# A change to a kernel

A Trainium2 kernel in raw Bass. Each change is traced through the code before it is run; then its result is given, and at the end why.

## The inputs

From the reference program:

~~~python
D_MODEL = 1024
BATCH = 1
SEQ = 2048
DEPTH = 1
MLA_HEADS = 8
MLA_Q_RANK = 256
MLA_KV_RANK = 128
MLA_NOPE_DIM = 64
MLA_ROPE_DIM = 32
MLA_QK_DIM = MLA_NOPE_DIM + MLA_ROPE_DIM
MLA_V_DIM = 64
MLA_WIDTH = MLA_HEADS * MLA_V_DIM
DSA_HEADS = 8
DSA_KV_HEADS = 2
DSA_HEAD_DIM = 64
DSA_WIDTH = DSA_HEADS * DSA_HEAD_DIM
DSA_ROT_DIM = DSA_HEAD_DIM // 4
IDX_HEADS = 8
IDX_DIM = 32
IDX_ROT_DIM = IDX_DIM // 4
INDEX_TOPK_MAX = 256
ROPE_THETA = 500000.0
Q_BLOCK = 128
NORM_EPS = 1e-6
IN_SPLITS = (
    MLA_Q_RANK, MLA_KV_RANK, MLA_ROPE_DIM, MLA_WIDTH,
    DSA_HEADS * DSA_HEAD_DIM, DSA_KV_HEADS * DSA_HEAD_DIM,
    DSA_KV_HEADS * DSA_HEAD_DIM, DSA_WIDTH,
    IDX_HEADS * IDX_DIM, IDX_DIM, IDX_HEADS,
    D_MODEL, D_MODEL,
)
D_IN = sum(IN_SPLITS)
N_MIXERS = 4
EPS = 1e-6
NEG = -1e30
BIG = 1e30
T5_BUCKETS = 32
T5_MAX_DIST = 128
ATTN_HEADS = 16
HEAD_DIM = D_MODEL // ATTN_HEADS
KV_HEADS = 4
GQA = ATTN_HEADS // KV_HEADS
SWA_WINDOW = 128
RWKV_HEAD = 64
def setup_inputs(seed=0):
    out = dict(first_inputs(seed))
    for name, value in second_inputs(seed + 1).items():
        if name != "x":
            out[name + "_2"] = value
    return out
def setup_inputs(seed=0):
    import zlib
    import numpy as np
    out = dict(_drawn_inputs(seed))
    spreads = {}
    factors = {'norm_gain': 8.0,
     'b_merge': 8.0,
     'mla_q_norm': 8.0,
     'mla_kv_norm': 8.0,
     'mla_q_gain': 8.0,
     'mla_k_gain': 8.0,
     'dsa_q_gain': 8.0,
     'dsa_k_gain': 8.0,
     'norm_g_2': 5.798,
     'a_sinks_2': 64.0}
    for name, (base, spread) in spreads.items():
        noise = np.random.default_rng([zlib.crc32(name.encode()), seed]).standard_normal(out[name].shape)
        drawn = base * np.exp(spread * noise) if base else spread * noise
        out[name] = __import__('jax').numpy.asarray(drawn.astype(out[name].dtype))
    for name, factor in factors.items():
        out[name] = (out[name] * factor).astype(out[name].dtype)
    return out
~~~

## The kernel

This version passes the check below. Parts that the changes do not touch are left out, as marked.

~~~python
import math
from contextlib import ExitStack
import numpy as np
import concourse.bass as bass
from concourse import mybir
from concourse.alu_op_type import AluOpType as ALU
F32 = mybir.dt.float32
F32R = mybir.dt.float32r
BF16 = mybir.dt.bfloat16
I32 = mybir.dt.int32
ACT = mybir.ActivationFunctionType
AX = mybir.AxisListType
P = 128
T = 2048
NT = T // P
D = 1024
KD = D // P
# ... lines 18 to 20 left out
H = 8
QK, NOPE, ROPE_M = 96, 64, 32
HD = 64
KV = 2
# ... lines 25 to 36 left out
class Sems:
    def __init__(self, nc):
        self.nc, self.live = nc, []
    def __call__(self, name, count=None):
        if count is None:
            self.live.append(self.nc.alloc_semaphore(name=name))
            return self.live[-1]
        return [self(f"{name}{i}") for i in range(count)]
    def end_stage(self):
        self.nc.clear_and_free_semaphores(self.live)
        self.nc.all_engine_barrier()
        self.live = []
class Space:
    def __init__(self, nc, *ranges):
        self.nc, self.ranges = nc, [list(r) for r in ranges]
    def __call__(self, name, shape, dtype=F32):
        size = -(-math.prod(shape[1:]) * (2 if dtype == BF16 else 4) // 32) * 32
        for r in self.ranges:
            if r[1] - r[0] >= size:
                r[0] += size
                return self.nc.alloc_sbuf_tensor_at(name, shape, dtype, offset=r[0] - size)
        raise ValueError(f"no room for {name}")
# ... lines 59 to 91 left out
def stage_front(nc, sem, ident, a, h_dram, qkT, qbT, kbT, qiT, kiT, va, vb, wi, bias):
# ... lines 93 to 96 left out
    S = 4
    stores_of = lambda z: 96 if BLOCKS[z % 6] == 5 else 32
    stored_until = lambda z: sum(stores_of(y) for y in range(z % S, z, S))
    with ExitStack() as c:
        sb = lambda n, s, d=F32: c.enter_context(nc.sbuf_tensor(f"b_{n}", s, d))
# ... lines 102 to 119 left out
        junk = sb("junk", [P, D], BF16)
# ... lines 121 to 129 left out
        ss, ms, sd, rs = (sb(n, [P, NT]) for n in ("ss", "ms", "sd", "rs"))
# ... lines 131 to 139 left out
        raw = [qk[:].rearrange("p a n -> p (a n)")[:, x * D:(x + 1) * D] for x in range(3)] + [
            sq[:, x * D:(x + 1) * D] for x in range(2)]
        slots = len(raw)
# ... lines 143 to 148 left out
        w_in = sem("b_w_in", n_raw)
        x_in, h_stored = sem("b_x_in", 2), sem("b_h_stored", 2)
# ... lines 151 to 162 left out
        rows = lambda t: slice(t * P, (t + 1) * P)
# ... lines 164 to 184 left out
        def _(sp):
            def load_x(t):
                if t >= 2:
                    is_turned(sp, ("X", t - 2, 1))
                sp.dma_start(xt[:, t % 2], a["x"][0][rows(t), :]).then_inc(x_in[t % 2], 16)
# ... lines 190 to 194 left out
            def store_turned(t, b):
                z = place(t, b)
                free(sp, ("B", t, b))
                for half, src in ((0, th), (1, tl)):
# ... lines 199 to 203 left out
                    elif b == 4:
                        sp.dma_start(qbT[half, :, :, rows(t)].rearrange("j p t -> p j t"), x).then_inc(done, 16)
                    else:
                        sp.dma_start(kbT[half, :, rows(t)], x[:, 0]).then_inc(done, 16)
                        sp.dma_start(qiT[half, :, :, rows(t)].rearrange("j p t -> p j t"),
                                     x[:, 1:3]).then_inc(done, 16)
                        sp.dma_start(kiT[half, :, rows(t)], x[0:IDX, 3]).then_inc(done, 16)
            load_x(0)
            sp.dma_start(gain[:], a["norm_gain_p"]).then_inc(gain_in, 16)
            for n in range(n_w):
                if n >= slots:
                    sp.wait_ge(w_lo, 2 * (n - slots) + 2)
                sp.dma_start(raw[n % slots], a["w_front_p"][n]).then_inc(w_in[n], 16)
# ... lines 217 to 222 left out
            for n in range(n_w, n_raw):
                sp.wait_ge(w_lo, 2 * (n - slots) + 2)
                k = n - n_w
                if k < 2:
                    sp.dma_start(raw[n % slots][:, 0:H * QK], a["mla_w_uq"][0][rows(k), :]).then_inc(w_in[n], 16)
                else:
                    sp.dma_start(raw[n % slots], a["mla_w_ukv"][0]).then_inc(w_in[n], 16)
# ... lines 230 to 245 left out
        def _(act):
            def square_x(t):
                act.wait_ge(x_in[t % 2], 16 * (t // 2 + 1))
# ... lines 249 to 355 left out
            def round_part(x):
                for k in range(KD):
                    n = (x * KD + k) // 2
                    act.wait_ge(w_in[n], 16)
                    nc.scalar.activation(wh[x][:, k], raw_of(x, k), ACT.Copy).then_inc(w_hi, 1)
            def round_up():
                act.wait_ge(const_in, 16 * 5)
                for n in range(n_w, n_raw):
                    act.wait_ge(w_in[n], 16)
# ... lines 365 to 526 left out
        def _(pool):
# ... lines 528 to 555 left out
            def sign_tables():
                pool.wait_ge(trig_r, 2)
                for rd, f0 in FREQS:
                    h = rd // 2
                    for half in range(2):
                        at = slice(2 * f0 + half * h, 2 * f0 + half * h + h)
                        g.tensor_copy(cos2[:, :, at], red[:, 0, :, f0:f0 + h])
                        last = g.tensor_scalar(sin2[:, :, at], red[:, 1, :, f0:f0 + h],
# ... lines 564 to 586 left out
            def gains(t):
# ... lines 588 to 594 left out
                for n, (h0, h1) in enumerate(((0, H), (H, H + KV))):
# ... lines 596 to 601 left out
            g.memset(ident[:], 0.0)
            pool.drain()
            g.affine_select(out=ident[:], in_=ident[:], compare_op=ALU.not_equal, fill=1.0, base=0,
# ... lines 605 to 621 left out
        def _(pe):
            def turn(use):
# ... lines 624 to 642 left out
                for x, (r0, src) in enumerate(blocks):
                    last = nc.tensor.transpose(p_t[0:r0, r % 3, x * P:(x + 1) * P], src, ident[:])
# ... lines 645 to 666 left out
            def up_project(t, u):
# ... lines 668 to 680 left out
                if u < 2:
                    s = slice(4 * QK * u, 4 * QK * (u + 1))
# ... lines 683 to 685 left out
                else:
                    s = slice(GT * (u - 2), GT * (u - 1))
# ... lines 688 to 703 left out
class Attention:
# ... lines 705 to 723 left out
    def sync_unit(self, sp, n): ...
# ... lines 725 to 727 left out
def schedule(units, behind, lead, output_late, batched):
    steps, late = [], []
    blocks = 0
    for n in range(len(units) + behind):
        m = n - behind
        s_steps = []
        if n < len(units):
            for s in range(4):
                keys = units[n]["keys"][s]
                for c, k0 in enumerate(range(0, keys, GT)):
                    s_steps.append(("S", n, s, c, k0, min(GT, keys - k0), k0 + GT >= keys))
        b_steps = [("B", m, i, j, s0) for i, (j, s0) in enumerate(units[m]["blocks"])] + [("V", m)] if m >= 0 else []
# ... lines 740 to 766 left out
def stage_attention(nc, sem, tag, ident, layer):
    units = layer.units
    R, S = layer.depth, layer.split_ring
    steps = schedule(units, R - 1, layer.lead, layer.output_late,
                     layer.batched)
    n_b = [sum(len(u["blocks"]) for u in units[:n]) for n in range(len(units) + 1)]
    A = layer.score_banks
    B = 6 - A
    ring = lambda n, place: (n_b[n] + n + place) % B
    n_sub = lambda n, s: 4 * n + s
    with ExitStack() as c:
        sb = lambda n, s, d=F32: c.enter_context(nc.sbuf_tensor(f"{tag}_{n}", s, d))
# ... lines 779 to 781 left out
        shift = sb("shift", [P, R, 4])
        th = sb("th", [P, S, GT], F32R)
        tl = sb("tl", [P, S, GT], F32R)
        sums = sb("sums", [P, R, 4])
        inv = sb("inv", [P, 2, 4])
        spread = sb("spread", [P, 2, GT])
        halves = sb("halves", [P, 2, GT])
        lower = sb("lower", [HD, GT])
        ot = sb("ot", [HD, 2, GT])
        p_s = c.enter_context(nc.psum_tensor(f"{tag}_p_s", [P, A, GT], F32))
        p_t = c.enter_context(nc.psum_tensor(f"{tag}_p_t", [P, B, GT], F32))
        p_o = c.enter_context(nc.psum_tensor(f"{tag}_p_o", [P, 2, GT], F32))
        scored, moved, shifted, exped, turned, hi_done, lo_done, multiplied, inverted, inv_turned, spread_done, weighed, out_done = (
            sem(f"{tag}_{n}") for n in ("scored", "moved", "shifted", "exped", "turned", "hi_done",
                                        "lo_done", "multiplied", "inverted", "inv_turned", "spread_done",
                                        "weighed", "out_done"))
        stored, lowered = sem(f"{tag}_stored", 2), sem(f"{tag}_lowered")
# ... lines 799 to 805 stand in the diff
            ahead = layer.ahead
            for n in range(ahead):
                layer.load(sp, n)
            for n in range(len(units)):
                if n + ahead < len(units):
                    layer.load(sp, n + ahead)
                if n >= 1:
                    sp.wait_ge(out_done, n)
                    sp.dma_start(layer.store(n - 1), ot[:, (n - 1) % 2]).then_inc(stored[(n - 1) % 2], 16)
                layer.sync_unit(sp, n)
            n = len(units) - 1
            sp.wait_ge(out_done, n + 1)
            sp.dma_start(layer.store(n), ot[:, n % 2]).then_inc(stored[n % 2], 16)
            for p in range(2):
                sp.wait_ge(stored[p], 16 * len(range(p, len(units), 2)))
            layer.sync_end(sp)
        @block.tensor
        def _(pe):
# ... lines 824 to 826 left out
            def multiply():
                n, place, j, s0 = behind.pop(0)
                b = n_b[n] + place
# ... lines 830 to 837 left out
                if layer.packed:
                    nc.tensor.matmul(out, v, hi, start=place == 0, stop=False)
                    pe.wait_ge(lo_done, b + 1)
                    nc.tensor.matmul(out, v, lo, start=False, stop=last).then_inc(multiplied, 1)
                else:
                    nc.tensor.matmul(out[0:HD], v[:, 0:HD], hi, start=place == 0, stop=False)
                    nc.tensor.matmul(out[0:HD], v[:, HD:P], hi, start=False, stop=False)
                    pe.wait_ge(lo_done, b + 1)
                    nc.tensor.matmul(out[0:HD], v[:, 0:HD], lo, start=False, stop=last)\
                        .then_inc(multiplied, 1)
            def wait_bank(n, place):
                r = n_b[n] + n + place - B
                if r < 0:
                    return
                m = max(x for x in range(n + 1) if n_b[x] + x <= r)
                if r - n_b[m] - m == len(units[m]["blocks"]):
                    pe.wait_ge(spread_done, m + 1)
                else:
                    pe.wait_ge(lo_done, r - m + 1)
            for step in steps:
# ... lines 858 to 865 left out
                elif step[0] == "B":
# ... lines 867 to 870 left out
                    for s in range(s0, 4):
                        last = nc.tensor.transpose(p_t[:, ring(n, place), s * P:(s + 1) * P],
                                                   probs[:, n % R, s, j * P:(j + 1) * P], ident[:])
# ... lines 874 to 877 left out
                elif step[0] == "V":
# ... lines 879 to 882 left out
                    for s in range(4):
                        last = nc.tensor.transpose(p_t[:, ring(n, place), s * P:(s + 1) * P],
                                                   inv[:, n % 2, s:s + 1].broadcast_to([P, P]), ident[:])
# ... lines 886 to 889 left out
        def _(dve):
            layer.dve_start(dve)
            i = 0
            for step in steps:
                if step[0] == "S":
                    _, n, s, ch, k0, w, last = step
                    if ch == 0:
                        layer.wait_bias(dve, n, s)
                        if n >= R and s == 0:
                            dve.wait_ge(turned, n_b[n - R + 1])
# ... lines 900 to 924 left out
                elif step[0] == "B":
                    _, n, place, j, s0 = step
                    b = n_b[n] + place
# ... lines 928 to 930 left out
                    nc.vector.tensor_tensor(tl[:, b % S, s0 * P:GT], p_t[:, ring(n, place), s0 * P:GT],
                                            th[:, b % S, s0 * P:GT].bitcast(F32),
                                            ALU.subtract).then_inc(lo_done, 1)
# ... lines 934 to 939 left out
                elif step[0] == "O":
                    n = step[1]
                    dve.wait_ge(multiplied, n_b[n + 1])
                    dve.wait_ge(spread_done, n + 1)
                    if not layer.packed:
                        if n >= 2:
                            dve.wait_ge(stored[n % 2], 16 * (n // 2))
# ... lines 947 to 954 left out
        def _(act):
            layer.act_start(act)
            for step in steps:
# ... lines 958 to 966 left out
                elif step[0] == "B":
                    _, n, place, j, s0 = step
                    b = n_b[n] + place
# ... lines 970 to 982 left out
        def _(pool):
            layer.pool_start(pool)
            for n in range(len(units)):
                layer.pool_unit(pool, n)
                if layer.packed:
# ... lines 988 to 992 left out
                    if n >= 2:
                        pool.wait_ge(stored[n % 2], 16 * (n // 2))
                    nc.gpsimd.tensor_tensor(ot[:, n % 2], halves[0:HD, n % 2], lower[:],
                                            ALU.add).then_inc(out_done, 1)
class Mla(Attention):
    scale = QK ** -0.5
    def __init__(self, qkT, va, oT, bias_job):
        self.qkT, self.va, self.oT, self.bias_job = qkT, va, oT, bias_job
        self.of = [(h, NG - 1 - g if h % 2 else g) for h in range(H) for g in range(NG)]
        self.units = [dict(keys=[P * (NG * g + s + 1) for s in range(4)],
                           blocks=[(j, max(0, j - 4 * g)) for j in range(4 * g + 4)])
                      for _, g in self.of]
    def setup(self, nc, sem, ident, ctx, sems):
        sb = lambda n, s, d=F32: ctx.enter_context(nc.sbuf_tensor(f"mla_{n}", s, d))
        self.nc, self.sems = nc, sems
# ... lines 1008 to 1025 left out
    def sync_unit(self, sp, n):
        if n % NG == 2 and n // NG < self.bias_job.pieces:
            self.bias_job.store(sp, n // NG)
    def sync_end(self, sp):
        self.bias_job.finish(sp)
    def load(self, sp, n):
        h, g = n // NG, n % NG
        p = h % 2
        if h == 0:
            at, blocks = slice(g * GT, (g + 1) * GT), slice(4 * g, 4 * g + 4)
            done = self.first_in[g]
        elif g == 0:
            at, blocks, done = slice(0, T), slice(0, NT), self.in_[p]
        else:
            return
        if h >= 2 and g == 0:
            sp.wait_ge(self.sems["multiplied"], self.sems["n_b"][NG * (h - 1)])
        for half in range(2):
            sp.dma_start(self.q[half][:, p, at].bitcast(F32), self.qkT[half, h, :, at]).then_inc(done, 16)
            sp.dma_start(self.k[half][:, p, at].bitcast(F32), self.qkT[half, H + h, :, at]).then_inc(done, 16)
        sp.dma_start(self.v[:, p, blocks].bitcast(F32),
                     self.va[at, h * P:(h + 1) * P].rearrange("(j p) d -> p j d", p=P)).then_inc(done, 16)
# ... lines 1048 to 1078 left out
def index_steps(tiles, chunks):
# ... lines 1080 to 1083 left out
    steps, given = [("W", 0), ("W", 1)], 0
    def give(count):
        nonlocal given
        for _ in range(min(count, total - given)):
# ... lines 1088 to 1096 left out
        before, after = tiles[n - 1] if n else None, tiles[n - 2] if n >= 2 else None
# ... lines 1098 to 1120 left out
def stage_index(nc, sem, ident, qiT, kiT, wi, mask, h_dram, w_in, b_merge, gates):
    with ExitStack() as c:
        sb = lambda n, s, d=F32: c.enter_context(nc.sbuf_tensor(f"i_{n}", s, d))
# ... lines 1124 to 1157 left out
        k_in, stored, bias_in, w_loaded, w_hi, w_split, filled, evacuated = (
            sem(f"i_{n}") for n in ("k_in", "stored", "bias_in", "w_loaded", "w_hi", "w_split", "filled",
# ... lines 1160 to 1177 left out
        def _(sp):
            def load(n):
# ... lines 1180 to 1182 left out
                sp.dma_start(ws[:], w_in[:, c0:c0 + P].rearrange("(k p) n -> p k n", p=P)).then_inc(w_loaded, 16)
# ... lines 1184 to 1186 left out
            for g in range(NG):
                s = slice(4 * g, 4 * g + 4)
# ... lines 1189 to 1193 left out
            for u in range(NG * len(wanted)):
# ... lines 1195 to 1199 left out
                sp.dma_start(gates[row:row + P, g * GT:(g + 1) * GT], ob[:, u % 2]).then_inc(g_stored[u % 2], 16)
# ... lines 1201 to 1203 left out
        def _(pe):
            pe.wait_ge(k_in, 80)
            n = 0
            for step in steps:
# ... lines 1208 to 1219 left out
                elif step[0] == "R":
                    pe.wait_ge(counted, step[1] - tiles[0] + 1)
                    nc.tensor.transpose(p_l[0:1, 0:P], left[:], ident[:]).then_inc(turned, 1)
                elif step[0] == "G":
# ... lines 1224 to 1230 left out
                    s = slice(4 * g, 4 * g + 4)
# ... lines 1232 to 1277 left out
        def _(pool):
# ... lines 1279 to 1290 left out
            def fix(t):
# ... lines 1292 to 1294 left out
                else:
                    if t >= 1:
                        pool.wait_ge(stored, 16 * t)
# ... lines 1298 to 1303 left out
                pool.dma_start(mask[t * P:(t + 1) * P, 0:keys], bias[:, 0:keys]).then_inc(stored, 16)
# ... lines 1305 to 1310 left out
            def halve(t, i):
# ... lines 1312 to 1315 left out
                at = less[:, t % 2:t % 2 + 1]
                nc.gpsimd.tensor_scalar(at, side[:], widths[:, t % 2, i:i + 1], at, ALU.mult,
# ... lines 1318 to 1333 left out
            pool.wait_ge(stored, 16 * NT)
        @block.vector
        def _(dve):
# ... lines 1337 to 1341 left out
            for step in steps:
# ... lines 1343 to 1378 left out
                elif step[0] == "T":
                    above_mid = bias[:, 0:keys]
                    dve.wait_ge(stored, 16 * t)
# ... lines 1382 to 1425 left out
class Dsa(Attention):
    scale = HD ** -0.5
    def __init__(self, qbT, kbT, vb, mask, oT):
        self.qbT, self.kbT, self.vb, self.mask, self.oT = qbT, kbT, vb, mask, oT
        self.units = [dict(keys=[P * (t + 1)] * 4, blocks=[(j, 0) for j in range(t + 1)])
                      for t in range(NT) for g in range(KV)]
    def setup(self, nc, sem, ident, ctx, sems):
        sb = lambda n, s, d=F32: ctx.enter_context(nc.sbuf_tensor(f"dsa_{n}", s, d))
        self.nc, self.sems = nc, sems
        self.q = sb("q", [P, 2, H, P], F32R)
        self.k_hi = sb("k_hi", [P, KV, T], F32R)
        self.k_lo = sb("k_lo", [P, KV, T], F32R)
        self.v = sb("v", [P, NT, KV, P], F32R)
        self.m = sb("mask", [P, 2, T], BF16)
        self.q_in, self.m_in = sem("dsa_q_in", 2), sem("dsa_m_in", 2)
        self.kv_in = sem("dsa_kv_in", NG)
    def load(self, sp, n):
        t, g = n // KV, n % KV
        if g:
            return
        if t >= 2:
            sp.wait_ge(self.sems["moved"], self.sems["n_s"][KV * (t - 1)])
        at = slice(t * P, (t + 1) * P)
        for half in range(2):
            sp.dma_start(self.q[half * HD:(half + 1) * HD, t % 2].bitcast(F32),
                         self.qbT[half].rearrange("j (r d) t -> d (j r) t", d=HD)[:, :, at])\
                .then_inc(self.q_in[t % 2], 16)
        keys = P * (t + 1)
        sp.dma_start(self.m[:, t % 2, 0:keys], self.mask[at, 0:keys]).then_inc(self.m_in[t % 2], 16)
        if t < 2:
            for group in (0,) if t == 0 else range(1, NG):
                self.load_keys(sp, group)
    def load_keys(self, sp, group):
        at, blocks = slice(group * GT, (group + 1) * GT), slice(4 * group, 4 * group + 4)
        k = [self.kbT[half].rearrange("(g d) t -> d g t", d=HD)[:, :, at] for half in range(2)]
        for dst, src in ((self.k_hi[0:HD], k[0]), (self.k_hi[HD:P], k[0]), (self.k_lo[0:HD], k[1]),
                         (self.k_lo[HD:P], k[1])):
            sp.dma_start(dst[:, :, at].bitcast(F32), src).then_inc(self.kv_in[group], 16)
        sp.dma_start(self.v[:, blocks].bitcast(F32),
                     self.vb[at].rearrange("(j p) (g e) -> p j g e", p=P, g=KV)).then_inc(self.kv_in[group], 16)
    def wait_scores(self, pe, n):
        t = n // KV
        pe.wait_ge(self.q_in[t % 2], 32 * (t // 2 + 1))
# ... lines 1469 to 1474 stand in the diff
        t, g = n // KV, n % KV
        q = self.q[:, t % 2, 4 * g + s]
        self.nc.tensor.matmul(out, q, self.k_hi[:, g, k0:k0 + w], start=True, stop=False)
        return self.nc.tensor.matmul(out, q, self.k_lo[:, g, k0:k0 + w], start=False, stop=True)
    def bias(self, n, s, k0, w):
        return self.m[:, n // KV % 2, k0:k0 + w]
    def values(self, n, j):
        return self.v[:, j, n % KV]
    def store(self, n):
        t, g = n // KV, n % KV
        rows = self.oT[g * 4 * HD:(g + 1) * 4 * HD, t * P:(t + 1) * P]
        return rows.rearrange("(h d) t -> d h t", d=HD)
def t5_one_hot():
    out = np.zeros((32, 3 * P), np.float32)
    for dist in range(WINDOW):
        if dist < 16:
            bucket = dist
# ... lines 1492 to 1496 left out
class BiasJob:
    pieces = 4
    def __init__(self, nc, ctx, one_hot, table, spread):
        self.nc, self.one_hot, self.table, self.spread = nc, one_hot, table, spread
        self.row = ctx.enter_context(nc.sbuf_tensor("t_row", [WH, 3 * P], F32))
    def start(self, sem, ctx, ps):
        sb = lambda n, s: ctx.enter_context(self.nc.sbuf_tensor(f"t_{n}", s, F32))
# ... lines 1504 to 1521 left out
    def start_spread(self, sem):
        self.stored = sem("t_stored")
    def store(self, sp, piece):
        n = P // self.pieces
        sp.dma_start(self.spread[:, piece * n:(piece + 1) * n],
                     self.row[:].unsqueeze(1).broadcast_to([WH, n, 3 * P])).then_inc(self.stored, 16)
    def finish(self, sp):
        sp.wait_ge(self.stored, 16 * self.pieces)
BAND_SCALE = HD ** -0.5
UNITS = NT * WKV
CHUNKS = 3
# ... lines 1533 to 1550 left out
class FinalInputs:
    def __init__(self, nc, at, band, w_z, hT, oT):
        self.w_z, self.hT, self.oT, self.gain = w_z, hT, oT, band.gain
        self.zh, self.zl = (nc.alloc_sbuf_tensor_at(f"f_z{half}", [P, KD, D], F32R, offset=at + 2 * BAND_W * x)
                            for x, half in enumerate("hl"))
        self.hs = nc.alloc_sbuf_tensor_at("f_hs", [P, 2, 2, KD, 2 * P], F32R, offset=at + 4 * BAND_W)
        self.x = nc.alloc_sbuf_tensor_at("f_x", [P, 2, D], F32, offset=at + 6 * BAND_W)
        self.a = nc.alloc_sbuf_tensor_at("f_a", [P, KD, 2 * P], F32, offset=at + 6 * BAND_W + 8192)
        self.z_in = [nc.alloc_semaphore(name=f"f_z_in{k}") for k in range(KD)]
        self.h_in = [nc.alloc_semaphore(name=f"f_h_in{x}") for x in range(2)]
        self.a_in = nc.alloc_semaphore(name="f_a_in")
# ... lines 1562 to 1570 left out
def stage_banded(nc, sem, ident, x1, rs, band, spread, hT, oT, at, final):
# ... lines 1572 to 1577 left out
    ring = {use: r for r, use in enumerate(uses)}
    with ExitStack() as c:
        space = Space(nc, (at + 6 * BAND_W + 8192, nc.sbuf_usable_end))
        sb = lambda n, s, d=F32: space(f"win_{n}", s, d)
        wh, wl, xt, gain, sink, x_in, const_in = (band.wh, band.wl, band.xt, band.gain, band.sink, band.x_in,
                                                  band.const_in)
# ... lines 1584 to 1606 left out
        x_stored, stored = (sem(f"win_{n}", 2) for n in ("x_stored", "stored"))
# ... lines 1608 to 1618 left out
        raw = [probs[:, x].rearrange("p h k -> p (h k)") for x in range(3)] + [
            x[:].rearrange("p a n -> p (a n)") for x in (ot, lower)]
        raw_of = lambda k: raw[k // 2][:, k % 2 * GT:(k % 2 + 1) * GT]
# ... lines 1622 to 1628 left out
        def _(sp):
            def load_x(t):
                if t >= 2:
                    is_turned(sp, ("X", t - 2, 1))
                band.load_x(sp, t)
            for n in range(KD // 2):
                sp.dma_start(raw[n], band.w_qkv[late * KD // 2 + n]).then_inc(w_in_done[n], 16)
            z_after = {52: (0, 1), 58: (2,), 59: (3, 4), 60: (5,), 61: (6, 7)}
            for m in range(2 * WKV + UNITS):
# ... lines 1638 to 1641 left out
                if u >= 0:
                    t, g = divmod(u, WKV)
                    sp.wait_ge(out_done, u + 1)
                    sp.dma_start(oT[g * 4 * HD:(g + 1) * 4 * HD, t * P:(t + 1) * P].rearrange("(h d) t -> d h t", d=HD),
                                 ot[0:HD, u % 2].rearrange("p (h t) -> p h t", t=P)).then_inc(stored[u % 2], 16)
# ... lines 1647 to 1652 left out
                if u == 58:
                    sp.wait_ge(projected, CHUNKS * NT)
                    for p in range(2):
                        sp.wait_ge(x_stored[p], 32 * NT // 2)
                        sp.wait_ge(stored[p], 64)
# ... lines 1658 to 1660 left out
            for p in range(2):
                sp.wait_ge(stored[p], 16 * UNITS // 2)
        @block.gpsimd
        def _(pool):
# ... lines 1665 to 1673 left out
            def normalise_x(t):
                pool.wait_ge(x_in[t % 2], 16 * (t // 2 + 1))
                nc.gpsimd.tensor_scalar(xt[:, t % 2], xt[:, t % 2], rs[:, t:t + 1], None, ALU.mult)\
# ... lines 1677 to 1713 left out
        def _(pe):
            def turn(use):
# ... lines 1716 to 1728 left out
                for x, src in enumerate(blocks):
                    last = nc.tensor.transpose(p_t[:, r % 3, x * P:(x + 1) * P], src, ident[:])
# ... lines 1731 to 1746 left out
            def score(u):
# ... lines 1748 to 1751 left out
                for half in range(2):
                    if u >= 1:
                        pe.wait_ge(moved, 4 * (u - 1) + 2 * half + 2)
                    for x in (2 * half, 2 * half + 1):
# ... lines 1756 to 1760 left out
                        for y, slot in enumerate(reversed(tiles)):
# ... lines 1762 to 1765 left out
            def turn_probs(u, j):
# ... lines 1767 to 1770 left out
                for x in range(4):
                    last = nc.tensor.transpose(p_t[:, r % 3, x * P:(x + 1) * P],
                                               probs[:, u % 3, x, j * P:(j + 1) * P], ident[:])
                last.then_inc(turned, 1)
            def values(u):
# ... lines 1776 to 1780 left out
                for n, (j, slot) in enumerate(blocks):
                    free(pe, ("B", u, j))
                    z = block_index(u, j) % 3
                    for half, src in enumerate((th, tl)):
# ... lines 1785 to 1895 left out
        def _(dve):
# ... lines 1897 to 1907 left out
            def turn(use):
# ... lines 1909 to 1912 left out
                if kind == "X":
                    s = slice(4 * j, 4 * j + 4)
# ... lines 1915 to 1954 left out
            def join(u):
                dve.wait_ge(lowered, u + 1)
                if u >= 2:
                    dve.wait_ge(stored[u % 2], 16 * (u // 2))
# ... lines 1959 to 1989 left out
                    invert(m - 5)
                if n > last_slot and (n - last_slot) % 2 == 1 and (n - last_slot) // 2 < KD:
                    split_z((n - last_slot) // 2)
BAND_W = 16384
class BandInputs:
    def __init__(self, nc, ctx, at, x1, gain, sinks, w_qkv):
        self.x1, self.gain_dram, self.sinks, self.w_qkv = x1, gain, sinks, w_qkv
        self.gain = ctx.enter_context(nc.sbuf_tensor("win_gain", [P, KD], F32))
        self.sink = ctx.enter_context(nc.sbuf_tensor("win_sink", [P, WH], F32))
        self.wh, self.wl = ([nc.alloc_sbuf_tensor_at(f"win_w{half}{ch}", [P, KD, GT], F32R,
                                                     offset=at + BAND_W * (2 * ch + x)) for ch in range(CHUNKS)]
                            for x, half in enumerate("hl"))
        self.xt = nc.alloc_sbuf_tensor_at("win_xt", [P, 2, D], F32, offset=at + 2 * CHUNKS * BAND_W)
        self.const_in = nc.alloc_semaphore(name="win_const_in")
        self.x_in = [nc.alloc_semaphore(name=f"win_x_in{x}") for x in range(2)]
    def load_consts(self, sp):
        sp.dma_start(self.gain[:], self.gain_dram).then_inc(self.const_in, 16)
# ... lines 2007 to 2023 stand in the diff
        wh = sb("wh", [P, KD, D], F32R)
        wl = sb("wl", [P, KD, D], F32R)
# ... lines 2026 to 2040 stand in the diff
                                    "a_lo", "filled", "added", "squared", "meaned", "rooted"))
# ... lines 2042 to 2048 stand in the diff
        def halves_of(n):
            if n < KD:
                return tuple(y[:, n].rearrange("p x k f -> p (x k f)") for y in (bh, bl))
            return wh[:, n - KD], wl[:, n - KD]
        @block.sync
        def _(sp):
# ... lines 2055 to 2069 stand in the diff
                    sp.wait_ge(summed, 2 * n - 2)
                for y in range(2):
                    r = 1024 * (y + 1) + 2 * q * P
                    sp.dma_start(m[:, n % 2, y], gates[r:r + 2 * P].rearrange("(f p) t -> p f t", p=P)[:, :, tok(g)])\
                        .then_inc(m_in[n % 2], 16)
            def load_x(t):
                if t >= 2:
                    sp.wait_ge(stored[t % 2], 16 * (t // 2))
                    sp.wait_ge(squared, t - 1)
                sp.dma_start(x[:, t % 2], residual[rows(t), :]).then_inc(x_in[t % 2], 16)
            def store(t):
                sp.wait_ge(added, t + 1)
# ... lines 2082 to 2094 stand in the diff
                if n < KD + 6:
                    load_m(n - KD + 2)
            band.load_consts(sp)
            sp.wait_ge(w_lo, 2 * KD)
            load_x(0)
            load_x(1)
            for g in range(2, n_groups + 1):
                for n in range(4 * g, min(4 * g + 4, 4 * n_groups)):
                    if n % 4 == 0:
                        load_o(g)
                    load_m(n)
                if g == n_groups:
                    sp.wait_ge(o_lo, 2 * n_groups)
                    for n in range(4):
                        load_band(n)
                for t in (2 * g - 4, 2 * g - 3):
                    store(t)
# ... lines 2112 to 2117 left out
            band.load_x(sp, 0)
            band.load_x(sp, 1)
            store(NT - 2)
            store(NT - 1)
            for p in range(2):
                sp.wait_ge(stored[p], 16 * (NT // 2))
        @block.tensor
        def _(pe):
            def branch(g):
                for f in range(KD):
# ... lines 2128 to 2131 left out
                    for y in range(2):
                        if f == 0:
                            pe.wait_ge(o_lo, 2 * g + y + 1)
                        for k in range(KO):
                            last = mm3(nc.tensor, p_b[:, f % 4, y], (bh[:, f, y, k], bl[:, f, y, k]),
                                       (oh[:, y, k], ol[:, y, k]), start=k == 0, stop=k == KO - 1)
                    last.then_inc(branched, 1)
            def multiply(t):
                g, s = t // 2, slice(t % 2 * P, (t % 2 + 1) * P)
# ... lines 2141 to 2159 left out
        def _(act):
            def round_weights(n):
                act.wait_ge(w_in[n], 16)
                nc.scalar.activation(halves_of(n)[0], raw[n % slots], ACT.Copy).then_inc(w_hi, 1)
# ... lines 2164 to 2176 left out
            def square(t):
# ... lines 2178 to 2182 left out
                nc.scalar.activation(junk[:], x[:, t % 2], ACT.Square, accum_out=ss[:, t:t + 1]).then_inc(squared, 1)
                act.wait_ge(meaned, t + 1)
                nc.scalar.activation(sd[:, t:t + 1], ms[:, t:t + 1], ACT.Sqrt).then_inc(rooted, 1)
            def round_band(ch):
                if ch == 0:
                    act.wait_ge(band.const_in, 32)
                    act.wait_ge(branched, KD * n_groups)
                for k in range(KD):
                    n = KD * ch + k
                    act.wait_ge(band_in[n // 2], 16)
                    nc.scalar.activation(band.wh[ch][:, k], band_part(n), ACT.Copy,
                                         scale=band.gain[:, k:k + 1]).then_inc(band_hi, 1)
# ... lines 2195 to 2214 left out
        def _(pool):
            for n in range(2 * n_groups):
                pool.wait_ge(o_hi, n + 1)
                nc.gpsimd.tensor_tensor(ol[:, n % 2], o[:, n % 2], oh[:, n % 2].bitcast(F32),
                                        ALU.subtract).then_inc(o_lo, 1)
        @block.vector
        def _(dve):
            def split_weights(n):
                dve.wait_ge(w_hi, n + 1)
                hi, lo = halves_of(n)
                nc.vector.tensor_tensor(lo, raw[n % slots], hi.bitcast(F32), ALU.subtract).then_inc(w_lo, 1)
            def gate_group(g):
                for y in range(2):
                    dve.wait_ge(o_in[y], 32 * (g + 1))
                    nc.vector.tensor_tensor(o[:, y], o[:, y], gate[:, y], ALU.mult).then_inc(gated, 1)
            def weigh(g, f):
                n, c = KD * g + f, 4 * g + f // 2
                dve.wait_ge(branched, n + 1)
                dve.wait_ge(m_in[c % 2], 32 * (c // 2 + 1))
# ... lines 2234 to 2239 left out
            def split_a(g):
                for q in range(4):
                    dve.wait_ge(a_hi, 4 * g + q + 1)
                    y = slice(2 * q, 2 * q + 2)
                    nc.vector.tensor_tensor(al[:, y], merged[:, y], ah[:, y].bitcast(F32),
                                            ALU.subtract).then_inc(a_lo, 1)
            def add(t):
                dve.wait_ge(x_in[t % 2], 16 * (t // 2 + 1))
# ... lines 2248 to 2250 left out
            def mean(t):
                dve.wait_ge(squared, t + 1)
                nc.vector.tensor_scalar(ms[:, t:t + 1], ss[:, t:t + 1], 1.0 / D, EPS, ALU.mult,
                                        ALU.add).then_inc(meaned, 1)
            def invert(t):
                dve.wait_ge(rooted, t + 1)
                nc.vector.reciprocal(rs[:, t:t + 1], sd[:, t:t + 1])
            def split_band(ch):
                for k in range(KD):
                    n = KD * ch + k
                    dve.wait_ge(band_hi, n + 1)
                    nc.vector.scalar_tensor_tensor(out=band.wl[ch][:, k], in0=band_part(n),
                                                   scalar=band.gain[:, k:k + 1], in1=band.wh[ch][:, k].bitcast(F32),
# ... lines 2264 to 2293 left out
def stage_final(nc, sem, given, x1, w_out, final_gain, out, at):
    GO = 2 * P
    n_groups = T // GO
    BANKS = KD // 2
    with ExitStack() as c:
        space = Space(nc, (at + 6 * BAND_W + 16384, nc.sbuf_usable_end))
        sb = lambda n, s, d=F32: space(f"f_{n}", s, d)
        zh, zl, hs, a, x, h_in, a_in = given.zh, given.zl, given.hs, given.a, given.x, given.h_in, given.a_in
        oh = sb("oh", [P, KD, D], F32R)
        ol = sb("ol", [P, KD, D], F32R)
        z = sb("z", [P, 2, 2, GO])
        ah = sb("ah", [P, KD, GO], F32R)
        al = sb("al", [P, KD, GO], F32R)
        f_gain = sb("f_gain", [P, D])
        junk = sb("junk", [P, D], BF16)
        ss, ms, sd, fs = (sb(n, [P, NT]) for n in ("ss", "ms", "sd", "fs"))
        p_z = c.enter_context(nc.psum_tensor("f_p_z", [P, BANKS, 2, GO], F32))
        p_y = c.enter_context(nc.psum_tensor("f_p_y", [P, 2, 2, GT], F32))
        w_in = sem("f_w_in", KD)
        r_in, stored = (sem(f"f_{n}", 2) for n in ("r_in", "stored"))
# ... lines 2314 to 2318 left out
        rows = lambda t: slice(t * P, (t + 1) * P)
        raw = [x[:, 0], x[:, 1], f_gain[:]]
        slots = len(raw)
        @block.sync
        def _(sp):
            def load_h(g):
                if g >= 2:
                    sp.wait_ge(z_made, BANKS * (g - 1))
                given.load_h(sp, g)
            def load_a(g):
                if g >= 1:
                    sp.wait_ge(a_lo, BANKS * g)
                given.load_a(sp, g)
            def load_r(t):
                if t >= 2:
                    sp.wait_ge(stored[t % 2], 16 * (t // 2))
                sp.dma_start(x[:, t % 2], x1[rows(t), :]).then_inc(r_in[t % 2], 16)
            def store(t):
                sp.wait_ge(done, t + 1)
                sp.dma_start(out[rows(t), :], x[:, t % 2]).then_inc(stored[t % 2], 16)
            for k in range(KD):
                if k >= slots:
                    sp.wait_ge(w_lo, k - slots + 1)
                sp.dma_start(raw[k % slots], w_out[rows(k), :]).then_inc(w_in[k], 16)
# ... lines 2343 to 2354 left out
            for p in range(2):
                sp.wait_ge(stored[p], 16 * NT // 2)
        @block.tensor
        def _(pe):
# ... lines 2359 to 2368 left out
            def multiply(t):
                g, s = t // 2, slice(t % 2 * P, (t % 2 + 1) * P)
# ... lines 2371 to 2389 left out
        def _(act):
# ... lines 2391 to 2403 left out
            def square(t):
# ... lines 2405 to 2407 left out
                nc.scalar.activation(junk[:], x[:, t % 2], ACT.Square, accum_out=ss[:, t:t + 1]).then_inc(squared, 1)
# ... lines 2409 to 2412 left out
            for k in range(KD):
                act.wait_ge(w_in[k], 16)
                nc.scalar.activation(oh[:, k], raw[k % slots], ACT.Copy).then_inc(w_hi, 1)
# ... lines 2416 to 2434 left out
        def _(dve):
            def split_a(g):
                for b in range(BANKS):
                    dve.wait_ge(a_hi, BANKS * g + b + 1)
                    y = slice(2 * b, 2 * b + 2)
                    nc.vector.tensor_tensor(al[:, y], a[:, y], ah[:, y].bitcast(F32), ALU.subtract).then_inc(a_lo, 1)
            def add(t):
# ... lines 2442 to 2446 left out
                nc.vector.tensor_scalar(ms[:, t:t + 1], ss[:, t:t + 1], 1.0 / D, EPS, ALU.mult,
# ... lines 2448 to 2455 left out
            for k in range(KD):
                dve.wait_ge(w_hi, k + 1)
                nc.vector.tensor_tensor(ol[:, k], raw[k % slots], oh[:, k].bitcast(F32),
# ... lines 2459 to 2468 left out
def program(nc, a, out):
    with ExitStack() as c:
        sem = Sems(nc)
        dram = lambda n, *s, d=F32: nc.dram_tensor(f"scratch_{n}", s, d).ap()
        gates = dram("gates", 3072, T)
        qkT, va = dram("qkT", 2, 2 * H, QK, T), dram("va", T, 2 * H * HD)
        qbT, kbT, vb = dram("qbT", 2, 4, P, T), dram("kbT", 2, P, T), dram("vb", T, 2 * KV * HD)
        qiT, kiT, wi = dram("qiT", 2, 2, P, T), dram("kiT", 2, IDX, T), dram("wi", T, H)
        h_dram = dram("h", 2, P, NT, D)
        mask = dram("mask", T, T, d=BF16)
        oaT, obT = dram("oaT", H * HD, T), dram("obT", H * HD, T)
        x1 = dram("x1", T, D)
        h2T, o2T = dram("h2T", 2, P, KD, T), dram("o2T", WH * HD, T)
        spread = dram("spread", WH, P, 3 * P)
        ident = c.enter_context(nc.sbuf_tensor("ident", [P, P], F32))
        rs = c.enter_context(nc.sbuf_tensor("rs_2", [P, NT], F32))
        with ExitStack() as c1:
            bias = BiasJob(nc, c1, a["one_hot"], a["t5_table_2"], spread)
            stage_front(nc, sem, ident, a, h_dram, qkT, qbT, kbT, qiT, kiT, va, vb, wi, bias)
            sem.end_stage()
            stage_attention(nc, sem, "mla", ident, Mla(qkT, va, oaT, bias))
            sem.end_stage()
# ... lines 2491 to 2505 stand in the diff
        stage_final(nc, sem, final, x1, a["a_w_out_2"][0], a["final_g_2"], out[0], at)
        sem.end_stage()
def front_layouts(given):
    by_part = lambda x, n: np.ascontiguousarray(x.reshape(n, P).T)
    w = given["w_in"][0]
    packed = np.zeros((3, KD, P, GT), w.dtype)
    for part, (columns, _) in enumerate(PARTS):
        for c0, n, at in columns:
            packed[part, :, :, at:at + n] = w[:, c0:c0 + n].reshape(KD, P, n)
    packed = packed.reshape(3 * KD // 2, 2, P, GT).transpose(0, 2, 1, 3).reshape(3 * KD // 2, P, 2 * GT)
    columns = [(WH * HD, GT), (0, GT), (GT, GT)]
    qkv = np.stack([given["a_w_in_2"][0][:, c0:c0 + n] for c0, n in columns]).reshape(CHUNKS * KD // 2, 2, P, GT)
    qkv = np.ascontiguousarray(qkv.transpose(0, 2, 1, 3).reshape(CHUNKS * KD // 2, P, 2 * GT))
    return {"w_qkv_p": qkv, "norm_g_2_p": by_part(given["norm_g_2"], KD), "w_front_p": np.ascontiguousarray(packed), "norm_gain_p": by_part(given["norm_gain"], KD),
            "c_gain_p": by_part(np.concatenate([given["mla_q_norm"][0], given["mla_kv_norm"][0]]), 3),
            "positions_p": by_part(given["positions"], NT)}
def branch_layout(w_mla, w_dsa):
    w = np.stack([w_mla, w_dsa]).reshape(2, 4, P, KD, P)
    return np.ascontiguousarray(w.transpose(3, 2, 0, 1, 4).reshape(KD, P, D))
_INS = ["x", "positions", "norm_gain", "w_in", "b_merge", "mla_q_norm", "mla_w_uq", "mla_kv_norm",
        "mla_w_ukv", "mla_q_gain", "mla_k_gain", "dsa_q_gain", "dsa_k_gain", "w_branch_mla",
        "w_branch_dsa", "w_out", "t5_table_2", "norm_g_2", "final_g_2", "a_w_in_2", "a_sinks_2",
        "a_w_out_2"]
def kernel(**inputs):
# ... lines 2530 to 2532 left out
    given = {name: np.ascontiguousarray(inputs[name]) for name in _INS}
    given["one_hot"] = t5_one_hot()
    given["w_branch_p"] = branch_layout(given["w_branch_mla"][0], given["w_branch_dsa"][0])
    given.update(front_layouts(given))
    arrays, aps = {}, {}
    for name, x in given.items():
        arrays[f"in_{name}"] = x
        aps[name] = nc.dram_tensor(f"in_{name}", x.shape, mybir.dt.from_np(x.dtype), kind="ExternalInput").ap()
    out = nc.dram_tensor("out_x", (1, T, D), F32, kind="ExternalOutput").ap()
# ... lines 2542 to 2544 left out
~~~

## The check

Each version is built for the chip and then run in the instruction-level simulator with its race detector on. The run must end, and the outputs must be finite and agree with the reference within bounds. A version can fail by a data race, a semaphore race, a deadlock, NaN or inf, wrong values, a read of memory that it has not written, or a refusal by the build. The simulator fills memory that was never written with NaN and refuses most reads of bytes that still belong to an earlier tile.

## Change 1, to the kernel above

~~~diff
--- before.py
+++ after.py
@@ -799,7 +799,7 @@
         n_s = [sum(-(-k // GT) for u in units[:n] for k in u["keys"]) for n in range(len(units) + 1)]
         output_read = weighed if layer.packed else out_done
         layer.setup(nc, sem, ident, c, dict(exped=exped, inverted=inverted, multiplied=multiplied, moved=moved,
-                                            lo_done=lo_done, n_b=n_b, n_s=n_s))
+                                            lo_done=lo_done, n_b=n_b, n_s=n_s, stored=stored))
         block = c.enter_context(nc.Block())
         @block.sync
         def _(sp):
@@ -1469,6 +1469,11 @@
         if n % (4 * KV) == 0:
             pe.wait_ge(self.kv_in[t // 4], 16 * 5)
     def wait_values(self, pe, n): ...
+    def sync_unit(self, sp, n):
+        if n == 4 * KV:
+            for p in range(2):
+                sp.wait_ge(self.sems["stored"][p], 16 * KV)
+            self.merge_in.load_first(sp)
     def wait_bias(self, dve, n, s):
         dve.wait_ge(self.m_in[n // KV % 2], 16 * (n // KV // 2 + 1))
     def scores(self, out, n, s, k0, w):
@@ -2007,17 +2012,42 @@
         sp.dma_start(self.sink[:], self.sinks.partition_broadcast(P)).then_inc(self.const_in, 16)
     def load_x(self, sp, t):
         sp.dma_start(self.xt[:, t % 2], self.x1[t * P:(t + 1) * P, :]).then_inc(self.x_in[t % 2], 16)
-def stage_merge(nc, sem, oaT, obT, gates, w_branch, w_out, residual, out, rs, at, band):
+class MergeInputs:
+    def __init__(self, nc, at, oaT, obT, gates, w_branch):
+        self.sources, self.gates, self.w_branch = (oaT, obT), gates, w_branch
+        self.o, self.gate = (nc.alloc_sbuf_tensor_at(f"m_{n}", [P, 2, 4, 2 * P], F32, offset=at + 8192 * x)
+                             for x, n in enumerate(("o", "gate")))
+        self.x = nc.alloc_sbuf_tensor_at("m_x", [P, 2, D], F32, offset=at + 16384)
+        self.junk = nc.alloc_sbuf_tensor_at("m_junk", [P, D], F32, offset=at + 24576)
+        self.raw = [self.x[:, 0], self.x[:, 1], self.junk[:]]
+        self.o_in = [nc.alloc_semaphore(name=f"m_o_in{x}") for x in range(2)]
+        self.w_in = [nc.alloc_semaphore(name=f"m_w_in{x}") for x in range(2 * KD)]
+    def load_o(self, sp, g, y):
+        at = slice(g * 2 * P, (g + 1) * 2 * P)
+        sp.dma_start(self.o[:, y], self.sources[y].rearrange("(k p) t -> p k t", p=P)[:, :, at])\
+            .then_inc(self.o_in[y], 16)
+        sp.dma_start(self.gate[:, y], self.gates[y * 512:(y + 1) * 512].rearrange("(k p) t -> p k t", p=P)[:, :, at])\
+            .then_inc(self.o_in[y], 16)
+    def load_branch(self, sp, n):
+        sp.dma_start(self.raw[n % len(self.raw)], self.w_branch[n]).then_inc(self.w_in[n], 16)
+    def load_first(self, sp):
+        self.load_branch(sp, 0)
+        for y in range(2):
+            self.load_o(sp, 0, y)
+        for n in range(1, len(self.raw)):
+            self.load_branch(sp, n)
+def stage_merge(nc, sem, given, gates, w_out, residual, out, rs, at, band):
     GO = 2 * P
     n_groups = T // GO
     KO = 4
     with ExitStack() as c:
-        space = Space(nc, (at, nc.sbuf_usable_end))
+        space = Space(nc, (at, at + 5 * BAND_W), (at + 6 * BAND_W, at + 11 * BAND_W), (at + 5 * BAND_W, at + 6 * BAND_W),
+                      (at + 11 * BAND_W + 28672, nc.sbuf_usable_end))
+        o, gate, x, junk, raw, o_in, w_in = (given.o, given.gate, given.x, given.junk, given.raw, given.o_in,
+                                             given.w_in)
         sb = lambda n, s, d=F32: space(f"m_{n}", s, d)
         bh = sb("bh", [P, KD, 2, KO, P], F32R)
         bl = sb("bl", [P, KD, 2, KO, P], F32R)
-        o = sb("o", [P, 2, KO, GO])
-        gate = sb("gate", [P, 2, KO, GO])
         oh = sb("oh", [P, 2, KO, GO], F32R)
         ol = sb("ol", [P, 2, KO, GO], F32R)
         m = sb("m", [P, 2, 2, 2, GO])
@@ -2026,15 +2056,12 @@
         merged = sb("merged", [P, KD, GO])
         ah = sb("ah", [P, KD, GO], F32R)
         al = sb("al", [P, KD, GO], F32R)
-        x = sb("x", [P, 2, D])
-        junk = sb("junk", [P, D])
         ss, ms, sd = (sb(n, [P, NT]) for n in ("ss", "ms", "sd"))
         p_b = c.enter_context(nc.psum_tensor("m_p_b", [P, 4, 2, GO], F32))
         p_y = c.enter_context(nc.psum_tensor("m_p_y", [P, 2, 2, GT], F32))
-        w_in = sem("m_w_in", 2 * KD)
         n_band = 2 * KD // 2
         band_in, band_hi, band_lo = sem("m_band_in", n_band), sem("m_band_hi"), sem("m_band_lo")
-        o_in, m_in, x_in, stored = (sem(f"m_{n}", 2) for n in ("o_in", "m_in", "x_in", "stored"))
+        m_in, x_in, stored = (sem(f"m_{n}", 2) for n in ("m_in", "x_in", "stored"))
         (w_hi, w_lo, gated, o_hi, o_lo, branched, weighed, summed, a_hi, a_lo, filled, added, squared, meaned,
          rooted) = (
             sem(f"m_{n}") for n in ("w_hi", "w_lo", "gated", "o_hi", "o_lo", "branched", "weighed", "summed", "a_hi",
@@ -2042,7 +2069,6 @@
         block = c.enter_context(nc.Block())
         rows = lambda t: slice(t * P, (t + 1) * P)
         tok = lambda g: slice(g * GO, (g + 1) * GO)
-        raw = [x[:, 0], x[:, 1], junk[:]]
         slots = len(raw)
         band_raw = [y.rearrange("p k t -> p (k t)") for y in (o[:, 0], o[:, 1], gate[:, 0], gate[:, 1])]
         band_part = lambda n: band_raw[n // 2 % 4][:, n % 2 * GT:(n % 2 + 1) * GT]
@@ -2055,15 +2081,14 @@
             def load_w(n):
                 if n >= slots:
                     sp.wait_ge(w_lo, n - slots + 1)
-                src = w_branch[n] if n < KD else w_out[rows(n - KD), :]
-                sp.dma_start(raw[n % slots], src).then_inc(w_in[n], 16)
+                if n < KD:
+                    given.load_branch(sp, n)
+                else:
+                    sp.dma_start(raw[n % slots], w_out[rows(n - KD), :]).then_inc(w_in[n], 16)
             def load_o(g):
-                for y, src in enumerate((oaT, obT)):
-                    if g >= 1:
-                        sp.wait_ge(o_lo, 2 * g - 1 + y)
-                    sp.dma_start(o[:, y], src.rearrange("(k p) t -> p k t", p=P)[:, :, tok(g)]).then_inc(o_in[y], 16)
-                    sp.dma_start(gate[:, y], gates[y * 512:(y + 1) * 512].rearrange("(k p) t -> p k t", p=P)
-                                 [:, :, tok(g)]).then_inc(o_in[y], 16)
+                for y in range(2):
+                    sp.wait_ge(o_lo, 2 * g - 1 + y)
+                    given.load_o(sp, g, y)
             def load_m(n):
                 g, q = divmod(n, 4)
                 if n >= 2:
@@ -2082,13 +2107,11 @@
                 sp.dma_start(out[rows(t), :], x[:, t % 2]).then_inc(stored[t % 2], 16)
             def load_band(n):
                 sp.dma_start(band_raw[n % 4], band.w_qkv[n]).then_inc(band_in[n], 16)
-            load_w(0)
-            load_o(0)
             load_m(0)
-            for n in range(1, KD):
+            load_m(1)
+            for n in range(slots, KD):
                 load_w(n)
-                if n == 3:
-                    load_m(1)
+                if n == slots:
                     load_o(1)
             for n in range(KD, 2 * KD):
                 load_w(n)
@@ -2491,15 +2514,18 @@
         stage_index(nc, sem, ident, qiT, kiT, wi, mask, h_dram, a["w_in"][0],
                     a["b_merge"][0].rearrange("a n -> (a n)"), gates)
         sem.end_stage()
-        stage_attention(nc, sem, "dsa", ident, Dsa(qbT, kbT, vb, mask, obT))
-        sem.end_stage()
         w_in, qkv = a["a_w_in_2"][0], (WH + 2 * WKV) * HD
         band_space = c.enter_context(ExitStack())
         band = BandInputs(nc, band_space, -(-(nc.sbuf_base + 128) // 64) * 64, x1, a["norm_g_2_p"], a["a_sinks_2"][0],
                           a["w_qkv_p"])
         at = -(-nc.sbuf_base // 64) * 64
+        merge_in = MergeInputs(nc, at + 11 * BAND_W, oaT, obT, gates, a["w_branch_p"])
         final = FinalInputs(nc, at, band, w_in[:, qkv:qkv + D], h2T, o2T)
-        stage_merge(nc, sem, oaT, obT, gates, a["w_branch_p"], a["w_out"][0], a["x"][0], x1, rs, at, band)
+        dsa = Dsa(qbT, kbT, vb, mask, obT)
+        dsa.merge_in = merge_in
+        stage_attention(nc, sem, "dsa", ident, dsa)
+        sem.end_stage()
+        stage_merge(nc, sem, merge_in, gates, a["w_out"][0], a["x"][0], x1, rs, at, band)
         sem.end_stage()
         stage_banded(nc, sem, ident, x1, rs, band, spread, h2T, o2T, at, final)
         sem.end_stage()
~~~

### Trace

1. The diff, hunk by hunk.
 - `layer.setup` gets one more dict entry, `stored=stored`, the two-element list.
 - `Dsa.sync_unit` is new: at n == 8 it waits `stored[p] >= 32` for both p, then issues `merge_in.load_first`.
 - `MergeInputs` is new: `m_o`, `m_gate`, `m_x`, `m_junk` at fixed offsets from `at + 11 * BAND_W`, plus semaphores `m_o_in` (2) and `m_w_in` (16) taken from `nc.alloc_semaphore`.
 - `stage_merge` takes `given`; its `Space` becomes four ranges; o, gate, x, junk, raw, o_in, w_in come from `given`.
 - `load_w`, `load_o` and the sync prologue are rewritten; `load_m(1)` moves up, and the w loop starts at `slots`.
 - `program` builds band, merge_in and final before the dsa stage.

2. What `load_first` reads. It issues `w_branch[0]`, then for y = 0, 1 the o and gate tiles of group 0, then `w_branch[1]` and `[2]`. Group 0 is tokens 0 to 255. `oaT` was written by the mla stage, whose sync queue waits on its `stored` before the stage ends. `gates` was written by stage_index, whose stores increment `g_stored`; the stage ends before dsa. `obT[:, 0:256]` is written in the dsa stage itself.

3. Are the obT columns complete? Columns 0:256 are t = 0 and t = 1, thus units 0 to 3 (KV = 2). In the loop, `if n >= 1` issues store(n-1) before `layer.sync_unit(sp, n)`. At n = 8, stores 0 to 7 have been issued: stored[0] counts units 0, 2, 4, 6 and stored[1] units 1, 3, 5, 7, so each totals 64 at most. The wait is 16 * KV = 32. Units 0 and 2 give 32 on stored[0] if they finish first, but four stores may be in flight at once.

4. Can units 4 and 6 fill the count instead? The Trainium skill's "DMA: Bandwidth & Descriptors" warns that two DMAs in flight on one semaphore can meet a wait before the first has landed. Store n-1 needs `out_done >= n`. For the output of unit n >= 2, dve waits `stored[n % 2] >= 16 * (n // 2)` before writing ot. Unit 4's output is therefore written only after stored[0] >= 32, with only units 0 and 2 issued then; its store is issued only after out_done 5. So at the time store 4 is issued, 0 and 2 are complete. Likewise unit 6 waits for stored[0] >= 48. Does the same hold on the packed path? There pool waits the same `stored[n % 2]` before writing ot. So the value 32 is exact in meaning: it was reached before unit 4's store existed, and at n = 8 the wait is certainly past.

5. Is it also clean as a semaphore race? At n = 8 the sync queue has waited `out_done >= 8`, so unit 7's output wait (stored[1] >= 48) and unit 6's (stored[0] >= 48) already passed. The wait of 32 is met on every schedule, and later increments cannot make it ambiguous: its threshold is crossed by known increments that are ordered before.

6. Addresses during dsa. `at` is `nc.sbuf_base` rounded up to 64 after the two small band tiles. The merge tiles begin at at + 180224 and cover 28672 bytes: o 2*4*256*4 = 8192, gate 8192, x 2*1024*4 = 8192, junk 4096. End: at + 208896. Usable SBUF per partition is about 224 - 16 = 208 KiB = 212992 by the skill's size table. With `ident` 512, rs 64, gain 32, sink 64 and perhaps more, at is around 700 to 800, so the end is near 209700. That leaves about 3.3 KB. ss, ms, sd are 64 bytes each and fit in any remainder. `sbuf_base` itself can begin with some reserved bytes, unprinted; the passing version places bands similarly low.

7. Do dsa's own stack tiles reach at + 180224? Dsa setup: q 2*8*128*4 = 8192; k_hi 2*2048*4 = 16384; k_lo 16384; v 16*2*128*4 = 16384; mask 2*2048*2 = 8192. Sum 65536. The common ones: th and tl S*2048 each; shift, sums, inv small; spread 4096, halves 4096, lower 2048, ot 4096, about 14336. probs is [P, R, 4, T] in F32, seen from `probs[:, n % R, s, j * P:(j + 1) * P]`: 32768 bytes per ring place. R = `layer.depth`, whose value is in left-out lines. With R = 2: 65536; with R = 3: 98304. S perhaps 3 or 4: 12288 to 16384.
 - R = 3, S = 4: 65536 + 14336 + 98304 + 16384 = 194560, above 180224.
 - R = 3, S = 2: 65536 + 14336 + 98304 + 8192 = 186368, also above.
 - R = 2: 161792 at S = 4, below by 18432.

8. Which depth? Mla at the same stage: q and k at two halves, two places of T: 4 * 16384 = 65536, v 2*16*128*4 = 16384, sum 81920 for q, k and v, plus BiasJob's `t_row` 1536. With R = 3 that would be 81920 + 14336 + 98304 = 194560 plus th, tl at least 8192 = 202752, which could fit. `depth` may be per class and lies in lines 705 to 723; it is left out. The printed lines do not settle R for Dsa. The offset 11 * BAND_W, with the ranges of `Space` leaving that place out, is consistent with dsa below 180224 and proves nothing.

9. Band and final buffers overlap the dsa tiles by address, yet are they touched during dsa? `band.load_consts`, `band.load_x` and `load_band` are called in stage_merge or later, and FinalInputs only allocates. The gain and sink tiles are on the stack below `at`. Dsa's stack tiles start above these. Only `load_first` writes early.

10. `Space` in stage_merge, in first-fit order. Ranges: A = 81920, B = 81920, C = 16384, D = tail. bh 8*2*4*128*4 = 32768 goes to A; bl to A (65536, 16384 left). oh 2*4*256*4 = 8192 to A; ol 8192 to A, full. m 2*2*2*256*4 = 8192 to B. wh 32768 to B (40960), wl 32768 to B (73728), 8192 left. Lines between hold a tile or so (2026 to 2028; `merged`, ah, al follow): merged 8192 takes B's rest if free, ah 8192 and al 8192 fill C. One unprinted tile of a few KiB would compete; the sum so far is 32768*4 + 8192*6 = 180224, exactly A + B + C = 180224.

11. Then is any tile between m and wh unaccounted? The hunk header begins at 2026 with one context line before `merged` at 2028 or so; hunk `@@ -2026,15 +2056,12 @@` starts at `merged`, and line 2023 ends at m, while 2024 and 2025 are wh and wl. So the list is complete, and the exact fit matches. The tail takes only ss, ms, sd: 192 bytes.

12. Band splitting while tiles live. `band.xt` sits at +6*BAND_W to +8192, where m lands in B. The wh/wl of chunk 0 and 1 sit at 0 to 4 BAND_W: bh, bl. `round_band(0)` waits `branched >= 64`, so bh and bl are read out. Band wl chunk 1 reaches to 65536, still before oh at 65536. xt over m: `band.load_x(sp, 0)` comes after lines 2112 to 2117; previously the first-fit layout at `at` put bh, bl 0 to 65536, o, gate, oh, ol to 98304, and m at exactly 98304 = 6*BAND_W. So m kept its address, as did everything from m on: wh 106496, wl 139264, merged 172032. Now merged 172032 to 180224 is same; ah and al move to 81920 to 98304, chunk 2's wl region.

13. Does anything write chunk 2 early? `n_band = 2 * KD // 2` = 8 pairs, two chunks; stage_banded handles the late one after merge ends. So ah and al are safe. oh and ol, now 65536 to 81920, is chunk 2's wh: same reasoning.

14. Sync prologue counts. w 0, 1, 2 come from load_first; load_w(3) waits w_lo >= 1, matching slot 0. `load_o(1)` at n = 3 waits o_lo >= 1 then 2, produced by group 0, whose split by pool needs o, gate and, through act and dve, w 0, all from load_first. act round_weights on w 3 and later needs sp. load_m(1) carries no wait. If act rounds o group 0 after some weights, n = 3 may matter: previously load_o(1) sat at a like point, after load_w(1) to (some n), in the old code after load_w(3) as well. The position is the same, hence no cycle is added.

15. Semaphores. `end_stage` clears only `live`; m_w_in and m_o_in are not in it, so early increments survive. The early DMAs into m tiles are waited in stage_merge by w_in[0], w_in[1] and w_in[2] >= 16 and o_in >= 32; values start at 0 and total the same. `clear_and_free` of dsa semaphores involves none of these. Total semaphores: dsa adds 18 + f's 11 + band's 3 to its own 24 or so, below the 256 on the core, of which some are reserved.

16. Forecast: the early DMAs are ordered after mla, index and the four obT stores, the merge layout fits to the byte, and counts match. The riskiest access is the early read of obT[:, 0:256], closed by `stored[n % 2] >= 16 * (n // 2)` before each ot reuse plus the new wait. What stays open is dsa's top against at + 180224, set by an unprinted depth; a race there would be the failure. A pass is the likelier outcome.

Verdict before the run: it passes the check (chance of passing: 77 in 100).

### Result

The version passed the check. It also gave the right result on a Trainium2 chip.

## Why change 1 passed

A near version failed with a data race:

~~~text
RaceCondition: Single-core race (core 0)
READ(m_gate_21295) without proper synchronization with prior op WRITE(m_al_28980) which is DVE instruction #3772, but this READ is only synchronized with DVE instructions through #3771.
Prior Instruction I-32148 : DVE TensorTensor wait:S[m_a_hi]>=1 out=[dt.float32r@m_al_28980_set:[[2048, 128], [1, 512]]] in=[dt.float32@m_merged_28978_set:[[2048, 128], [1, 512]], dt.float32@m_ah_28979_set:[[2048, 128], [1, 512]]] op=AluOpType.subtract  update:S[m_a_lo]++1
[cut]
~~~

From that version to this one:

~~~diff
--- before.py
+++ after.py
@@ -2042,5 +2042,6 @@
     KO = 4
     with ExitStack() as c:
-        space = Space(nc, (at, at + 5 * BAND_W), (at + 6 * BAND_W, nc.sbuf_usable_end))
+        space = Space(nc, (at, at + 5 * BAND_W), (at + 6 * BAND_W, at + 11 * BAND_W), (at + 5 * BAND_W, at + 6 * BAND_W),
+                      (at + 11 * BAND_W + 28672, nc.sbuf_usable_end))
         o, gate, x, junk, raw, o_in, w_in = (given.o, given.gate, given.x, given.junk, given.raw, given.o_in,
                                              given.w_in)
~~~

The merge tiles now have fixed places: `m_o` starts at `at + 11 * BAND_W` = at + 180224, `m_gate` 8192 bytes on, and the block ends 28672 bytes later. The stage's own tiles must stay out of it. The four ranges of `Space` do that. bh, bl, oh and ol fill the first (81920 bytes); m, wh, wl and merged fill the second, up to at + 180224; ah and al fill the third, at + 81920 to at + 98304. The sum is 180224, an exact fit.

The near version had no third range, and its second ran to `nc.sbuf_usable_end`. First fit put ah at at + 180224, over `m_o`, and al at at + 188416, exactly over `m_gate`. The message shows that pair: a READ of `m_gate` against the DVE write of `m_al` that waits `m_a_hi >= 1`, the first subtract of `split_a(0)`. The reader is not named; likely it is `gate_group`. The rule comes from the code's arithmetic and the message: separate handles over the same bytes need an order.

The early read of obT columns 0 to 255 is covered by the wait `stored[p] >= 16 * KV`. Each reuse of `ot` waits `stored[n % 2] >= 16 * (n // 2)`, so no later store can fill that count.

The trace in hindsight. Steps 10 to 13 decided it: they place ah and al in the third range, clear of at + 180224, though they do not say that this keeps them off `m_o` and `m_gate`. Steps 3 to 5 close the obT read.
Step 3 is false: "four stores may be in flight at once". The ot waits allow one per semaphore, two in all; step 4 supplies the reason.
Step 10 is false: "Lines between hold a tile or so". Only wh and wl stand between m and merged.
Step 11 is false: "one context line before `merged`". `merged` is the first line of its hunk.
Step 12 is false: "as did everything from m on". ah and al come after m and moved, from at + 180224 and at + 188416 to at + 81920 and at + 90112, as the end of that step itself says.
Steps 7 and 8 guessed the shape of probs, R and S. The clean run answers the doubt for the simulator, and the right result on the chip agrees. Step 2 on gates and step 12 on xt over m rested on left-out lines.

To carry over. When buffers move to fixed addresses so that they can be loaded in an earlier stage, add up in bytes where first fit puts every remaining tile, and check that no range crosses the fixed block. Check also that the early load waits for stores whose semaphore count later stores cannot fill.
